# A change to a kernel

A Trainium2 kernel in Tile for eight cores. Each change is traced through the code before it is run; then its result is given, and at the end why.

## The inputs

From the reference program:

~~~python
D_MODEL = 1024
BATCH = 1
SEQ = 256
DEPTH = 2
MIX_WIDTH = D_MODEL
DN_HEAD_DIM = 128
DN_WIDTH = D_MODEL // 2
DN_HEADS = DN_WIDTH // DN_HEAD_DIM
SB_HEAD_DIM = 64
SB_WIDTH = MIX_WIDTH - DN_WIDTH
SB_HEADS = SB_WIDTH // SB_HEAD_DIM
CONV_K = 4
CHUNK = 64
SB_BLOCK = 128
D_FF = 2816
N_EXPERTS = 8
TOP_K = 2
D_FF_EXPERT = 3584
N_DENSE = (DEPTH + 1) // 2
N_MOE = DEPTH // 2
EPS = 1e-6
IN_SPLITS = (DN_WIDTH, DN_WIDTH, DN_WIDTH, DN_WIDTH, DN_HEADS, DN_HEADS, SB_WIDTH, SB_WIDTH, SB_WIDTH)
P_IN = sum(IN_SPLITS)
kernel_name = "hybrid_deltanet_stickbreaking_moe"
_drawn_inputs = setup_float32
def setup_float32(seed: int = 0) -> dict:
    key = jax.random.key(0)
    ks = jax.random.split(key, 19)
    def normal(k, shape, scale):
        return jax.random.normal(k, shape, jnp.float32) * scale
    def gain(k, shape):
        return 1.0 + 0.05 * jax.random.normal(k, shape, jnp.float32)
    x = normal(ks[0], (BATCH, SEQ, D_MODEL), 1.0)
    norm_mix_pre = gain(ks[1], (DEPTH, D_MODEL))
    norm_mix_post = gain(ks[2], (DEPTH, D_MODEL))
    norm_ffn_pre = gain(ks[3], (DEPTH, D_MODEL))
    norm_ffn_post = gain(ks[4], (DEPTH, D_MODEL))
    w_in = normal(ks[5], (DEPTH, D_MODEL, P_IN), D_MODEL ** -0.5)
    conv_w = normal(ks[6], (DEPTH, CONV_K, 3 * DN_WIDTH), CONV_K ** -0.5)
    dn_a_log = jnp.log(jax.random.uniform(ks[7], (DEPTH, DN_HEADS), jnp.float32, 1.0, 16.0))
    dt = jnp.exp(jax.random.uniform(ks[8], (DEPTH, DN_HEADS), jnp.float32, math.log(1e-3), math.log(1e-1)))
    dn_dt_bias = dt + jnp.log(-jnp.expm1(-dt))
    dn_norm_w = gain(ks[9], (DEPTH, DN_HEAD_DIM))
    sb_norm_w = gain(ks[10], (DEPTH, SB_HEAD_DIM))
    w_out = normal(ks[11], (DEPTH, MIX_WIDTH, D_MODEL), MIX_WIDTH ** -0.5)
    ffn_w_gate = normal(ks[12], (N_DENSE, D_MODEL, D_FF), D_MODEL ** -0.5)
    ffn_w_up = normal(ks[13], (N_DENSE, D_MODEL, D_FF), D_MODEL ** -0.5)
    ffn_w_down = normal(ks[14], (N_DENSE, D_FF, D_MODEL), D_FF ** -0.5)
    router_w = normal(ks[15], (N_MOE, D_MODEL, N_EXPERTS), D_MODEL ** -0.5)
    moe_w_gate = normal(ks[16], (N_MOE, N_EXPERTS, D_MODEL, D_FF_EXPERT), D_MODEL ** -0.5)
    moe_w_up = normal(ks[17], (N_MOE, N_EXPERTS, D_MODEL, D_FF_EXPERT), D_MODEL ** -0.5)
    moe_w_down = normal(ks[18], (N_MOE, N_EXPERTS, D_FF_EXPERT, D_MODEL), D_FF_EXPERT ** -0.5)
    return {"x": x, "norm_mix_pre": norm_mix_pre, "norm_mix_post": norm_mix_post,
            "norm_ffn_pre": norm_ffn_pre, "norm_ffn_post": norm_ffn_post, "w_in": w_in,
            "conv_w": conv_w, "dn_a_log": dn_a_log, "dn_dt_bias": dn_dt_bias, "dn_norm_w": dn_norm_w,
            "sb_norm_w": sb_norm_w, "w_out": w_out, "ffn_w_gate": ffn_w_gate, "ffn_w_up": ffn_w_up,
            "ffn_w_down": ffn_w_down, "router_w": router_w, "moe_w_gate": moe_w_gate,
            "moe_w_up": moe_w_up, "moe_w_down": moe_w_down}
def setup_float32(seed=0):
    import zlib
    import numpy as np
    out = dict(_drawn_inputs(seed))
    spreads = {}
    factors = {}
    for name, (base, spread) in spreads.items():
        noise = np.random.default_rng([zlib.crc32(name.encode()), seed]).standard_normal(out[name].shape)
        drawn = base * np.exp(spread * noise) if base else spread * noise
        out[name] = __import__('jax').numpy.asarray(drawn.astype(out[name].dtype))
    for name, factor in factors.items():
        out[name] = (out[name] * factor).astype(out[name].dtype)
    return out
def setup_inputs():
    return {k: jnp.asarray(v).astype(jnp.bfloat16) for k, v in setup_float32(0).items()}
~~~

## The kernel

This version passes the check below. Parts that the changes do not touch are left out, as marked.

~~~python
import math
from concourse import mybir
import concourse.bass as bass
from concourse.kernels.custom_comms.mesh import tile_mesh_einops_device
A = mybir.AluOpType
F = mybir.ActivationFunctionType
BF = mybir.dt.bfloat16
HF = mybir.dt.float16
FP = mybir.dt.float32
I32 = mybir.dt.int32
SYNC = mybir.DependencyInfo(mybir.DependencyClass.Sync, mybir.DependencyReason.DATA)
MESH = ("core_a", "core_b", "hbm")
GROUPS = [list(range(8))]
T = 256
D = 1024
NEG = -30000.0
EPS = 1e-6
FF = 3584
HSCALE = 1.0 / 16.0
def input_shard_spec():
    return {
        "ffn_w_gate": (None, None, MESH),
        "ffn_w_up": (None, None, MESH),
        "ffn_w_down": (None, MESH, None),
        "moe_w_gate": (None, MESH, None, None),
        "moe_w_up": (None, MESH, None, None),
        "moe_w_down": (None, MESH, None, None),
    }
class Kernel:
    def __init__(self, tc, ins, outs):
        self.tc, self.nc, self.ins, self.out = tc, tc.nc, ins, outs[0]
        self.uid = 0
    def nm(self, base):
        self.uid += 1
        return f"{base}_{self.uid}"
    TAGS = {
# ... lines 37 to 40 left out
    def sb(self, tag, shape, dt, pool=None):
        return (pool or self.mix).tile(shape, dt, name=self.nm(tag), tag=self.TAGS.get(tag, tag) if pool is None else tag)
    def ps(self, shape=(128, 512), dt=FP):
        return self.psum.tile(list(shape), dt, name=self.nm("ps"), tag="ps")
    def mm(self, out, lhsT, rhs, start, stop):
        return self.nc.tensor.matmul(out, lhsT, rhs, start=start, stop=stop)
    def warm(self, n, rhs):
        k, cols = rhs.partition_size(), rhs.free_size()
        for _ in range(n):
            self.mm(self.scr[:, 0:cols], self.ident16[0:k], rhs, True, True)
    def act(self, out, in_, func, **kw):
        return self.nc.scalar.activation(out=out, in_=in_, func=func, **kw)
    def tt(self, out, a, b, op, eng=None):
        return (eng or self.nc.vector).tensor_tensor(out=out, in0=a, in1=b, op=op)
    def ts(self, out, a, s1, s2, op0, op1=None, eng=None):
        kw = dict(out=out, in0=a, scalar1=s1, scalar2=s2, op0=op0)
        if op1 is not None:
            kw["op1"] = op1
        return (eng or self.nc.vector).tensor_scalar(**kw)
    def stt(self, out, a, s, b, op0, op1):
        return self.nc.vector.scalar_tensor_tensor(out=out, in0=a, scalar=s, in1=b, op0=op0, op1=op1)
    def cp(self, out, in_, eng=None):
        return (eng or self.nc.vector).tensor_copy(out=out, in_=in_)
    def a2a(self, out, in_):
        tile_mesh_einops_device(self.tc, out, in_, rearrange="R p S f -> S p R f", replica_groups=GROUPS)
    def ag(self, out, in_):
        tile_mesh_einops_device(self.tc, out, in_, repeat="R p f -> S p R f", replica_groups=GROUPS)
    def queue_moe(self):
        wg, wu, wd = (self.ins[k][0, 0] for k in ("moe_w_gate", "moe_w_up", "moe_w_down"))
        q = []
        half = FF // 2
        for h in range(2):
            for k in range(8):
                for dst, src in ((self.mg, wg), (self.mu, wu)):
                    t = dst[k][h]
                    if t is not None:
                        q.append((lambda t=t: t[:], src[k * 128:(k + 1) * 128, h * half:(h + 1) * half]))
        self.pref = [x for x in q if x[0] is not None]
    def queue_late(self, pool):
        wu, wd = (self.ins[k][0, 0] for k in ("moe_w_up", "moe_w_down"))
        half = FF // 2
        for k in self.late_up:
            self.mu[k][1] = pool.tile([128, half], BF, name=f"mu{k}_1")
            self.pref.append((lambda t=self.mu[k][1]: t[:], wu[k * 128:(k + 1) * 128, half:]))
        self.md = [pool.tile([128, 1024], BF, name=f"md{k}") for k in range(28)]
        for k in range(28):
            self.pref.append((lambda t=self.md[k]: t[:], wd[k * 128:(k + 1) * 128, :]))
    def prefetch(self, n, anchor=None):
        for _ in range(min(n, len(self.pref))):
            dst, src = self.pref.pop(0)
            i = self.nc.sync.dma_start(out=dst(), in_=src)
            if anchor is not None:
                self.tc.add_manual_dep(i.ins, anchor.ins.name, SYNC, reason="prefetch pacing")
    def load_win(self, l):
        nc, big = self.nc, self.big
        w = big.tile([128, 8, 578], BF, name=f"win{l}", tag="win")
# ... lines 97 to 110 left out
    def load_wout(self, l, anchor=None):
        w = self.big.tile([128, 8, 1024], BF, name=f"wout{l}", tag="wout")
        src = self.ins["w_out"][l]
        for o in (0, 64):
            d = self.nc.sync.dma_start(out=w[o:o + 64], in_=src[8 * o:8 * o + 512, :].rearrange("(r p) n -> p r n", p=64))
            if anchor is not None:
                self.tc.add_manual_dep(d.ins, anchor.ins.name, SYNC, reason="prefetch pacing")
        return w
    def constants(self):
        nc, c = self.nc, self.const
        g = nc.gpsimd
        def t(name, n, dt):
            return c.tile([128, n], dt, name=name, tag=name)
# ... lines 124 to 130 left out
        nc.vector.memset(zerof[:], 0.0)
        def sel(out, in_, cmp, fill, step=1, base=0, cm=-1, pat=None):
            g.affine_select(out=out, in_=in_, pattern=pat or [[step, 128]], compare_op=cmp, fill=fill, base=base,
                            channel_multiplier=cm)
        self.identf = t("identf", 128, FP)
        sel(self.identf[:], onef[:], A.is_equal, 0.0)
        self.ident = t("ident", 128, BF)
        g.tensor_copy(out=self.ident[:], in_=self.identf[:])
        self.ident16 = t("ident16", 128, HF)
# ... lines 140 to 172 left out
    def params(self):
        nc, ins = self.nc, self.ins
        prn = self.const.tile([64, 128], BF, name="prn", tag="prn")
# ... lines 176 to 178 left out
        ad = self.const.tile([128, 2, 8], BF, name="ad", tag="ad")
# ... lines 180 to 182 left out
        self.prm = self.const.tile([128, 96], FP, name="prmT", tag="prmT")
# ... lines 184 to 186 left out
    def params2(self):
        nc, ins = self.nc, self.ins
        prm = self.const.tile([128, 128], BF, name="prm", tag="prm")
# ... lines 190 to 200 left out
    def params3(self, prm):
# ... lines 202 to 205 left out
        self.ad = self.const.tile([128, 2, 2], FP, name="adc", tag="adc")
# ... lines 207 to 209 left out
        self.negA = self.const.tile([128, 2], FP, name="negA", tag="negA")
# ... lines 211 to 213 left out
    def make_diag(self, l, eng):
        dq = self.const.tile([128, 4, 128], BF, name=f"dq{l}", tag=f"dq{l}")
        dk = self.const.tile([128, 4, 128], BF, name=f"dk{l}", tag=f"dk{l}")
        dv = self.const.tile([64, 4, 64], BF, name=f"dv{l}", tag=f"dv{l}")
        r = 4 * l
        for t, n, o in ((dk, 128, 72), (dq, 128, 64), (dv, 64, 80)):
            for j in range(4):
                self.ts(t[:, j, :], self.ident[0:n, 0:n], self.prm[0:n, o + r + j:o + r + j + 1], None, A.mult, eng=eng)
        return dq, dk, dv
    def rsqrt(self, out, in_, scale=1.0, post=None):
        t = self.sb("rsq%d" % in_.free_size(), [128, in_.free_size()], FP)
        n = in_.partition_size()
        self.act(t[0:n], in_, F.Ln, bias=self.eps[0:n, 0:1], scale=scale)
        return self.act(out, t[0:n], F.Exp, scale=-0.5)
    def colnorm(self, y):
        sq = self.sb("nsq", [128, 8, 32], BF)
        self.act(sq[:], y, F.Square)
        p = self.ps()
        for c in range(8):
            self.mm(p[:, 0:32], self.ones[:], sq[:, c, :], c == 0, c == 7)
        if self.scr is not None:
            self.warm(5, sq[:].rearrange("p c t -> p (c t)"))
        r = self.sb("nr", [128, 32], FP)
        self.rsqrt(r[:], p[:, 0:32], scale=1.0 / D)
        return r
    def wvec(self, row):
        return self.prm[:, row:row + 8].unsqueeze(2).to_broadcast([128, 8, 32])
    def residual(self, y, l, row):
        r = self.colnorm(y)
        yw = self.sb("yw", [128, 8, 32], FP)
        self.tt(yw[:], y, self.wvec(row + 8 * l), A.mult)
        self.tt(yw[:], yw[:], r[:].unsqueeze(1).to_broadcast([128, 8, 32]), A.mult)
        self.tt(self.x[:], self.x[:], yw[:], A.add)
    def prenorm(self, l, row, pool=None):
        r = self.colnorm(self.x[:])
        xw = self.sb("xw", [128, 8, 32], FP)
        self.tt(xw[:], self.x[:], self.wvec(row + 8 * l), A.mult)
        h = self.sb("hs", [128, 8, 32], HF, pool)
        self.tt(h[:], xw[:], r[:].unsqueeze(1).to_broadcast([128, 8, 32]), A.mult)
        return h
    def residual_prenorm(self, *a):
        with self.tc.manual_schedule(engines={mybir.EngineType.DVE}):
            return self.residual_prenorm_body(*a)
    def residual_prenorm_body(self, y, l, row, l2, row2, pool=None):
        b3 = [128, 8, 32]
        def colsum(p, src):
            for c in range(8):
                self.mm(p, self.ones[:], src[:, c, :], c == 0, c == 7)
# ... lines 262 to 295 left out
        h = self.sb("hs", b3, HF, pool)
# ... lines 297 to 301 left out
    def gather_h(self, h):
        hr = self.sb("hr", [128, 8, 8, 32], HF)
        self.warm(10, h[:].rearrange("p c t -> p (c t)"))
        self.ag(hr[:].rearrange("p r c t -> p r (c t)"), h[:].rearrange("p c t -> p (c t)"))
        return (lambda c: hr[:, :, c, :]), hr
    def relayout(self, hr, pool=None):
        hc = self.sb("hc", [128, 8, 8, 32], HF, pool)
        v = hr[:].rearrange("p r c t -> p c r t")
        self.cp(hc[:, 0:5], v[:, 0:5])
        self.act(hc[:, 5:8], v[:, 5:8], F.Copy)
        return hc[:].rearrange("p c r t -> p c (r t)")
    def mixer(self, *a):
        E = mybir.EngineType
        with self.tc.manual_schedule(engines={E.PE, E.DVE}):
            return self.mixer_body(*a)
    def mixer_body(self, l, w, hmov, hstat, loads):
        nc, mm = self.nc, self.mm
        V, S, G = nc.vector, nc.scalar, nc.gpsimd
        dq, dk, dv = self.diag[l]
        def bc2(m):
            return m[:].unsqueeze(1).to_broadcast([128, 2, 128])
        def v2(ap):
            return ap.rearrange("p (b n) -> p b n", b=2)
        def tok(ap):
            return ap.rearrange("p (s t) -> p s t", s=8)
        def proj(out, off):
            for c in range(8):
                last = mm(out, w[:, c, off:off + 128], hmov(c), c == 0, c == 7)
            return last
# ... lines 331 to 336 left out
        def sig(n, tag, shape):
            e = self.sb(tag, shape, FP)
            def step(i, src=None):
                if i == 0:
                    self.act(e[:], src, F.Exp, scale=-1.0)
                elif i == 1:
                    self.act(e[:], e[:], F.Ln, bias=1.0)
                else:
                    return self.act(e[:], e[:], F.Exp, scale=-1.0)
            return e, step
# ... lines 347 to 411 left out
        ngc = self.sb("ngc", [128, 2], FP)
        self.ts(ngc[:], pgn[:, 0:2], -1.0, None, A.mult)
        ekn, nstep = sig(1, "ekn", [128, 256])
        nstep(0, pkn[:, 0:256])
# ... lines 416 to 435 left out
        bk = self.sb("bk", [128, 2], FP)
        self.ts(bk[:], pgn[:, 4:6], EPS, None, A.add)
        V.reciprocal(out=bk[:], in_=bk[:])
        self.tt(bk[:], bk[:], beta[:], A.mult)
        Nd = self.sb("Nd", [128, 2, 128], HF)
        for b in range(2):
            sl = slice(128 * b, 128 * b + 128)
            self.stt(Nd[:, b], pG[:, sl], bk[:, b:b + 1], Dn[:, sl], A.mult, A.mult)
        self.cp(cq[:, 0, 4:260], pq[:, 0:256])
        lk = self.sb("lk", [128, 2], FP)
        self.act(lk[:], pgn[:, 4:6], F.Ln, bias=self.eps[:, 0:1])
        self.act(za[:], za[:], F.Exp, scale=-1.0)
        self.act(za[:], za[:], F.Ln, bias=1.0)
        P = self.sb("P1", [128, 2, 128], HF)
        self.tt(P[:], Nd[:], bc2(self.ident16), A.add, eng=G)
        pvz = self.scrpool.tile([128, 512], FP, name=self.nm("pvz"), tag="scr")
        for c in range(4):
# ... lines 453 to 456 left out
        for b in range(2):
            nc.tensor.transpose(pM[:, 128 * b:128 * b + 128], Nd[:, b], self.ident16[:])
        for c in range(4, 8):
            mm(pvz[:, 0:256], w[:, c, 256:384], hmov(c), False, c == 7)
        Md = self.sb("Md", [128, 2, 128], HF)
        self.cp(Md[:], v2(pM[:, 0:256]))
        base = self.sb("base", [128, 5, 2], FP)
        G.memset(base[:], 0.0)
        self.cp(base[:, 1, :], gg[:, 2:4])
        self.tt(base[:, 3, :], pgn[:, 2:4], ngc[:], A.add)
        self.cp(base[:, 4, :], pgn[:, 0:2])
        arg = self.sb("arg", [128, 5, 2], FP)
        self.tt(arg[:], self.cf[:].unsqueeze(2).to_broadcast([128, 5, 2]), lk[:].unsqueeze(1).to_broadcast([128, 5, 2]), A.mult)
        anc = self.tt(arg[:], arg[:], base[:], A.add)
        self.prefetch(loads[1] + loads[2], anc)
        sc = self.sb("sc", [128, 5, 2], FP)
        self.act(sc[:], arg[:], F.Exp)
        evs = [lambda o, i: self.act(o, i, F.Copy), self.cp]
        def level(n, parts, evac):
            out = self.sb(f"lv{n}", [128, 2, parts[0]], HF)
            for b in range(2):
                p = self.ps()
                parts[1](b, p)
                evac[b](out[:, b], p[:, 0:parts[0]])
            return out
        def lv1(b, p):
            mm(p[:, 0:128], Md[:, b], Nd[:, b], True, True)
            mm(p[:, 128:256], Nd[:, b], Md[:, b], True, True)
# ... lines 485 to 491 left out
        na = self.sb("na", [128, 2], FP)
        self.ts(na[:], sc[:, 1, :], -1.0, None, A.mult)
        R = self.sb("R", [128, 2, 192], HF)
        for b in range(2):
            self.ts(R[:, b, 0:128], kn[:, 128 * b:128 * b + 128], sc[:, 4, b:b + 1], None, A.mult, eng=G)
        Do = self.sb("Do", [128, 256], FP)
        self.tt(v2(Do[:]), v2(Di[:]), bc2(self.mNoff), A.mult)
        No = self.sb("No", [128, 2, 128], HF)
        for b in range(2):
            sl = slice(128 * b, 128 * b + 128)
            self.stt(No[:, b], pG[:, sl], bk[:, b:b + 1], Do[:, sl], A.mult, A.mult)
        self.cp(cv[:, 4:260], pvz[0:64, 0:256])
        pcv = self.ps()
        def lv2(b, p):
            N2, M2 = L1[:, b, 0:128], L1[:, b, 128:256]
            mm(p[:, 0:128], M2, N2, True, True)
            mm(p[:, 128:256], N2, M2, True, True)
            mm(p[:, 256:384], M2, P[:, b], True, False)
            mm(p[:, 256:384], self.ident16[:], P[:, b], False, True)
        L2 = level(2, (384, lv2), evs)
        for b in range(2):
# ... lines 513 to 520 left out
        s = self.sb("sps", [128, 384], HF)
        self.tt(s[:], zr[:], za[:], A.add)
        kd = self.sb("kd", [128, 2, 128], HF)
        for b in range(2):
            self.ts(kd[:, b, :], kn[:, 128 * b:128 * b + 128], sc[:, 3, b:b + 1], None, A.mult, eng=G)
        pr = self.ps()
        def lv3(b, p):
            N4, M4, P2 = L2[:, b, 0:128], L2[:, b, 128:256], L2[:, b, 256:384]
            mm(p[:, 0:128], N4, M4, True, True)
            mm(p[:, 128:256], M4, P2, True, False)
            mm(p[:, 128:256], self.ident16[:], P2, False, True)
        L3 = level(3, (256, lv3), evs)
        mm(pr[:, 0:256], self.revtri[:], s[:, 0:256], True, False)
        mm(pr[:, 128:256], self.ones[:], s[:, 256:384], False, False)
        mm(pr[:, 0:256], nskT[:, 0:128], sqT[:], False, False)
        mm(pr[:, 0:128], self.ident[:], self.spos[:], False, True)
        mm(pr[:, 256:384], self.revtri[:], s[:, 256:384], True, False)
        mm(pr[:, 256:384], nskT[:, 128:256], sqT[:, 128:256], False, False)
        mm(pr[:, 256:384], self.ident[:], self.spos[:], False, True)
        qs = self.sb("qs", [128, 256], HF)
        self.tt(qs[:], pcq[:, 0:256], eq[:], A.mult)
        sqq = self.sb("sqq", [128, 256], BF)
        self.tt(sqq[:], qs[:], qs[:], A.mult, eng=G)
        ev, vstep = sig(3, "ev", [128, 128])
        ez, zstep = sig(4, "ez", [64, 256])
        vstep(0, pcv[:, 0:128])
# ... lines 547 to 551 left out
        vs = self.sb("vs", [128, 128], FP)
        self.tt(vs[:], pcv[:, 0:128], ev[:], A.mult)
        for b in range(2):
            self.ts(R[:, b, 128:192], vs[:, 64 * b:64 * b + 64], sc[:, 0, b:b + 1], None, A.mult)
        pMo = self.ps((128, 1024), HF)
        for b in range(2):
            nc.tensor.transpose(pMo[:, 128 * b:128 * b + 128], No[:, b], self.ident16[:])
        psq = self.ps()
        Mo = self.sb("Mo", [128, 2, 128], HF)
        self.act(Mo[:], v2(pMo[:, 0:256]), F.Copy)
        def lv4(b, p):
            M8, P3 = L3[:, b, 0:128], L3[:, b, 128:256]
            mm(p[:, 0:128], M8, P3, True, False)
            mm(p[:, 0:128], self.ident16[:], P3, False, True)
        X = level(4, (128, lv4), evs)
        mm(psq[:, 0:256], self.ones[:], sqq[:], True, True)
        W = self.sb("W", [128, 384], HF)
        self.act(W[:], pr[:, 0:384], F.Exp, scale=-1.0)
        def lv5(b, p):
            mm(p[:, 0:128], Mo[:, b], X[:, b], True, True)
            mm(p[:, 128:256], X[:, b], Mo[:, b], True, True)
            mm(p[:, 256:448], X[:, b], R[:, b], True, True)
# ... lines 574 to 582 left out
        zw = self.sb("zw", [64, 256], FP)
        pb = self.ps()
        mm(pb[64:128, 0:256], svn[:, 0, :], W[:, 0:256], True, False)
        mm(pb[64:128, 128:256], svn[:, 1, :], W[:, 256:384], False, True)
        def lv6(b, p):
            EN, EM, R1 = L5[:, b, 0:128], L5[:, b, 128:256], L5[:, b, 256:448]
            mm(p[:, 0:128], EM, EN, True, True)
            mm(p[:, 128:320], EN, R1, True, False)
            mm(p[:, 128:320], self.ident16[:], R1, False, True)
        L6 = level(6, (320, lv6), evs)
        self.stt(zw[:], pvz[64:128, 0:256], self.prm[64:128, 90 + l:91 + l], ez[:], A.mult, A.mult)
# ... lines 594 to 601 left out
        for b in range(2):
            E2, R2 = L6[:, b, 0:128], L6[:, b, 128:320]
            pu, pw = self.ps(), self.ps()
            mm(pu[:, 0:64], E2, R2[:, 128:192], True, False)
            mm(pu[:, 0:64], self.ident16[:], R2[:, 128:192], False, True)
            mm(pw[:, 0:128], R2[:, 0:128], E2, True, False)
            mm(pw[:, 0:128], R2[:, 0:128], self.ident16[:], False, True)
            if b == 0:
                self.ts(vn[0:64, 0, :], pu[0:64, 0:64], sc[0:64, 1, b:b + 1], None, A.mult)
                self.ts(u[64:128, b], pu[64:128, 0:64], sc[64:128, 1, b:b + 1], None, A.mult)
            else:
                self.ts(u[:, b], pu[:, 0:64], sc[:, 1, b:b + 1], None, A.mult)
            self.act(wT[:, b], pw[:, 0:128], F.Copy)
        osq = self.sb("osq", [128, 256], BF)
        S16s = []
        S32 = None
        po = None
        def out(n):
            b, hh = n // 2, n % 2
            r = slice(64 * hh, 64 * hh + 64)
            o = po[0:64, 64 * hh:64 * hh + 64]
            q = slice(0, 64 + 64 * hh)
            mm(o, vn[q, b, :], aT[q, b, 64 * hh:64 * hh + 64], True, n == 0)
            if n:
                mm(o, S16s[n - 1][:], qd[:, 64 * n:64 * n + 64], False, True)
        def tk(ap):
            return ap.rearrange("p (s t) -> p s t", s=4)
        def finish(b):
            sl = slice(128 * b, 128 * b + 128)
            self.act(osq[0:64, sl], po[0:64, 0:128], F.Square)
            self.tt(send[0:64, 4 * b:4 * b + 4, 0, :], tk(po[0:64, 0:128]), tk(zw[:, sl]), A.mult)
            pos = self.ps()
            mm(pos[0:64, 0:128], self.ones[0:64, 0:64], osq[0:64, sl], True, True)
            self.act(send[0:64, 4 * b:4 * b + 4, 1, :], tk(pos[0:64, 0:128]), F.Copy)
        for n in range(4):
            b, hh = n // 2, n % 2
# ... lines 638 to 640 left out
            if n:
                pvn = self.ps()
                mm(pvn[:, 0:64], wT[:, b], S16s[-1][:], True, True)
                if n != 2:
                    out(n - 1)
                anc = self.stt(vn[r, b, :], pvn[r, 0:64], na[r, b:b + 1], u[r, b, :], A.mult, A.add)
                if n == 1:
                    self.prefetch(loads[3], anc)
            if n < 3:
# ... lines 650 to 655 left out
                if n == 0:
                    self.cp(S16[:], pS[:, 0:64])
                    self.cp(Sn[:], pS[:, 0:64])
                else:
                    gl = eB[:, 64 * n + 63:64 * n + 64]
                    self.stt(S16[:], S32[:], gl, pS[:, 0:64], A.mult, A.add)
                    if n < 2:
                        self.stt(Sn[:], S32[:], gl, pS[:, 0:64], A.mult, A.add)
                S32 = Sn
                S16s.append(S16)
# ... lines 666 to 668 left out
            if n == 0:
                self.act(osq[64:128], pb[64:128, 0:256], F.Square)
                mm(pb[64:128, 256:512], self.ones[64:128, 0:64], osq[64:128], True, True)
                rb = self.sb("rb", [128, 256], FP)
                t = self.sb("rbt", [128, 256], FP)
                self.act(t[64:128], pb[64:128, 256:512], F.Ln, bias=self.eps[64:128, 0:1], scale=1.0 / 64)
                self.act(rb[64:128], t[64:128], F.Exp, scale=-0.5)
            if n == 1:
                finish(0)
                self.stt(send[64:128, :, 0, :], tok(pb[64:128, 0:256]), self.prm[64:128, 88 + l:89 + l], tok(rb[64:128]), A.mult, A.mult)
            if n == 3:
                out(3)
                finish(1)
        self.scr = self.scrpool.tile([128, 512], FP, name=self.nm("scr"), tag="scr")
        self.warm(9, osq[:])
        return send
    def outproj(self, l, send, w):
# ... lines 686 to 688 left out
        r5 = recv[0:64].rearrange("p (j e) a t -> p j e a t", e=2)
        self.anchor = self.tt(ss[:], r5[:, :, 0, 1, :], r5[:, :, 1, 1, :], A.add)
        rs = self.sb("ors", [64, 4, 32], FP)
        lt = self.sb("olt", [64, 128], FP)
        self.act(lt[:], ss[:].rearrange("p j t -> p (j t)"), F.Ln, bias=self.eps[0:64, 0:1], scale=1.0 / 128)
        self.act(rs[:].rearrange("p j t -> p (j t)"), lt[:], F.Exp, scale=-0.5)
        pm = self.sb("pm", [128, 8, 32], HF)
        self.act(pm[64:128], recv[64:128, :, 0, :], F.Copy)
        p5 = pm[0:64].rearrange("p (j e) t -> p j e t", e=2)
        for e in range(2):
            self.tt(p5[:, :, e, :], r5[:, :, e, 0, :], rs[:], A.mult)
        py = self.ps()
# ... lines 701 to 704 left out
    def ffn(self, wg, wu, wd, hmov, started):
        nc = self.nc
        nc.scalar.preload_act_table_set("silu_and_others")
        hid = self.sb("hid", [128, 3, 256], HF)
        for j in range(3):
            n = 128 if j < 2 else 96
            p = self.ps()
            for i, w in ((0, wg), (1, wu)):
# ... lines 713 to 718 left out
            self.act(sg[0:n], p[0:n, 0:256], F.Silu)
            self.stt(hid[0:n, j, :], p[0:n, 256:512], HSCALE, sg[0:n], A.mult, A.mult)
        nc.scalar.preload_act_table_set("natural_log_exp_and_others")
        part = self.sb("part", [128, 8, 8, 32], HF)
        for c in range(8):
            p = self.ps()
            for j in range(3):
                n = 128 if j < 2 else 96
                self.mm(p[:, 0:256], wd[0:n, j, 128 * c:128 * c + 128], hid[0:n, j, :], j == 0, j == 2)
            i_ = p[:, 0:256].rearrange("p (s t) -> p s t", s=8)
            if c % 2:
                self.act(part[:, :, c, :], i_, F.Copy)
            else:
                self.cp(part[:, :, c, :], i_)
        return part
    def reduce_scatter(self, part, rr, scale, pool=None):
        self.a2a(rr, part)
        if self.scr is not None:
            self.warm(10, part[:, 7, :])
        p = self.ps()
        ident = self.ident16 if scale == 1.0 else self.id16s
        for r in range(8):
            last = self.mm(p[:, 0:256], ident[:], rr[:, r], r == 0, r == 7)
        self.anchor = last
        return p[:, 0:256].rearrange("p (c t) -> p c t", c=8)
    def moe(self, *a):
        E = mybir.EngineType
        with self.tc.manual_schedule(engines={E.PE, E.DVE}):
            return self.moe_body(*a)
    def moe_body(self, h, pool, psum):
        nc, tc, mm = self.nc, self.tc, self.mm
        V, S, G = nc.vector, nc.scalar, nc.gpsimd
        def sb(tag, shape, dt):
            return self.sb(tag, shape, dt, pool)
        self.queue_late(pool)
        t14 = pool.tile([128, 7168], BF, name="t14a", tag="t14")
        hr = t14[:, 0:2048].bitcast(HF).rearrange("p (r c t) -> p r c t", r=8, c=8)
        self.ag(t14[:, 0:2048].bitcast(HF).rearrange("p (r f) -> p r f", r=8), h[:].rearrange("p c t -> p (c t)"))
        self.prefetch(2, self.anchor)
        gu = [psum.tile([128, 2, 256], FP, name=f"gu{i}") for i in range(3)]
        yp = [psum.tile([128, 2, 256], FP, name=f"yp{i}") for i in range(4)]
        misc = psum.tile([128, 512], FP, name="misc")
        for t in gu[0:2]:
            V.memset(t[:], 0.0)
        V.memset(gu[2][:], 0.0)
        self.scr = yp[3][:].rearrange("p a n -> p (a n)")
        self.warm(5, h[:].rearrange("p c t -> p (c t)"))
        lg = misc[:, 0:18].rearrange("p (b e) -> p b e", b=2)
        hc = t14[:, 2048:4096].bitcast(HF).rearrange("p (c r t) -> p c r t", c=8, r=8)
        v = hr.rearrange("p r c t -> p c r t")
        self.prefetch(100, self.cp(hc[:, 0:5], v[:, 0:5]))
        self.act(hc[:, 5:8], v[:, 5:8], F.Copy)
        hc = t14[:, 2048:4096].bitcast(HF).rearrange("p (c t) -> p c t", c=8)
        def hs(c, b):
            return hc[:, c, 128 * b:128 * b + 128]
        for b in range(2):
            for c in range(8):
                mm(lg[:, b, :], hs(c, b), self.rw[:, c, :], c == 0, c == 7)
        ls = sb("ls", [128, 2, 9], FP)
        self.cp(ls[:], lg)
        m8 = sb("m8", [128, 2, 8], FP)
        for b in range(2):
            V.max(out=m8[:, b, :], in_=ls[:, b, 0:8])
        own = ls[:, :, 8]
        selh = sb("selh", [128, 2], BF)
        self.tt(selh[:], own, m8[:, :, 1], A.is_ge)
        ptr = [yp[i][:].rearrange("p a n -> p (a n)").bitcast(HF) for i in range(2)]
        hn = t14[:, 4096:6144].bitcast(HF).rearrange("p (b d) -> p b d", b=2)
        for c in range(8):
            nc.tensor.transpose(ptr[0][:, 128 * c:128 * c + 128], hs(c, 0), self.ident16[:])
        mm(misc[:, 32:33], self.stri[:], selh[:, 0:1], True, True)
        mm(misc[:, 33:34], self.stri[:], selh[:, 1:2], True, False)
        mm(misc[:, 33:34], self.ones[:], selh[:, 0:1], False, True)
        mm(misc[:, 34:35], self.ones[:], selh[:, 0:1], True, False)
        mm(misc[:, 34:35], self.ones[:], selh[:, 1:2], False, True)
        for c in range(8):
            nc.tensor.transpose(ptr[1][:, 128 * c:128 * c + 128], hs(c, 1), self.ident16[:])
        d = sb("rd", [128, 2, 2], FP)
        sel = sb("sel", [128, 2], FP)
        self.tt(sel[:], own, m8[:, :, 1], A.is_ge)
        self.tt(d[:, 0, :], own, m8[:, :, 0], A.subtract)
        self.tt(d[:, 1, :], m8[:, :, 1], m8[:, :, 0], A.subtract)
        self.act(hn[:, 0, 0:512], ptr[0][:, 0:512], F.Copy)
        self.cp(hn[:, 0, 512:1024], ptr[0][:, 512:1024])
        pos = sb("pos", [128, 3], FP)
        self.cp(pos[:], misc[:, 32:35])
        Pm = sb("Pm", [128, 2, 256], HF)
        for b in range(2):
            self.ts(Pm[:, b, :], self.iota[:], pos[:, b:b + 1], sel[:, b:b + 1], A.is_equal, A.mult)
        self.act(hn[:, 1, 0:512], ptr[1][:, 0:512], F.Copy)
        self.act(hn[:, 1, 512:1024], ptr[1][:, 512:1024], F.Copy)
        ed = sb("red", [128, 2, 2], FP)
        self.act(ed[:], d[:], F.Exp)
        S.preload_act_table_set("silu_and_others")
        cnt = sb("cnt", [1, 1], I32)
        self.ts(cnt[:], pos[0:1, 2:3], 1.0, 256.0, A.max, A.min)
        xg = sb("xg", [128, 8, 256], BF)
        order = (2, 3, 0, 1)
        gate = sb("gate", [128, 2], FP)
        self.ts(ed[:, 1, :], ed[:, 1, :], 1.0, None, A.add)
        V.reciprocal(out=ed[:, 1, :], in_=ed[:, 1, :])
        self.tt(gate[:], ed[:, 0, :], ed[:, 1, :], A.mult)
        self.tt(gate[:], gate[:], sel[:], A.mult)
        for c in range(8):
            yb = yp[order[c // 2]]
            o = yb[:, c % 2, :]
            for b in range(2):
                mm(o, hn[:, b, 128 * c:128 * c + 128], Pm[:, b, :], b == 0, b == 1)
            if c in (1, 3):
                self.cp(xg[:, c - 1:c + 1, :], yb[:])
            elif c == 5:
                self.act(xg[:, c - 1:c + 1, :], yb[:], F.Copy)
            elif c == 6:
                self.cp(xg[:, 6, :], yb[:, 0])
            elif c == 7:
                self.act(xg[:, 7, :], yb[:, 1], F.Copy)
        Pg = sb("Pg", [128, 2, 256], BF)
        for b in range(2):
            self.ts(Pg[:, b, :], self.iota[:], pos[:, b:b + 1], gate[:, b:b + 1], A.is_equal, A.mult)
        reg = nc.tensor.shape_register(0)
        n = nc.tensor.value_load(cnt[0:1, 0:1], min_val=1, max_val=256)
        nc.tensor.move_shape([reg], [[(1, n)]])
        def dyn(ap):
            return ap.shape_from_register(reg)
        t14 = pool.tile([128, 7168], BF, name="t14b", tag="t14")
        hid = t14[:].rearrange("p (f n) -> p f n", f=28)
        PT = sb("PT", [128, 2, 256], BF)
        for f in range(28):
            t = gu[f % 3]
            h, o = f // 14, (f % 14) * 128
            for i, ws in ((0, self.mg), (1, self.mu)):
                for k in range(8):
                    mm(dyn(t[:, i, :]), ws[k][h][:, o:o + 128], dyn(xg[:, k, :]), k == 0, k == 7)
            sg = pool.tile([128, 256], BF, name=f"msg{f}", tag=f"msg{f % 3}")
            self.act(sg[:], t[:, 0, :], F.Silu)
            self.tt(hid[:, f, :], t[:, 1, :], sg[:], A.mult)
            if f == 2:
                zero = sb("zero", [1, 128], BF)
                V.memset(zero[:], 0.0)
                for t in yp:
                    mm(t[:].rearrange("p a n -> p (a n)"), zero[:], xg[0:1, 0:2, :].rearrange("p c t -> p (c t)"), True, False)
            if f == 4:
                mb = misc[:].bitcast(BF)
                for q in range(2):
                    for b in range(2):
                        nc.tensor.transpose(mb[:, 256 * q + 128 * b:256 * q + 128 * b + 128], Pg[:, b, 128 * q:128 * q + 128], self.ident[:])
                self.cp(PT[:], mb[:, 0:512].rearrange("p (q n) -> p q n", q=2))
        S.preload_act_table_set("natural_log_exp_and_others")
        def down(c, f):
            mm(dyn(yp[c // 2][:, c % 2, :]), self.md[f][:, 128 * c:128 * c + 128], dyn(hid[:, f, :]), False, f == 27 and c % 2 == 1)
        self.mw_close()
        fin = self.open_fin()
        xnat = self.xnat = self.sb("xn32", [32, 1024], FP, fin)
        for i in range(2):
            pb = misc if i else gu[1][:].rearrange("p a n -> p (a n)")
            for c in range(4):
                nc.tensor.transpose(pb[0:32, 128 * c:128 * c + 128], self.x[:, 4 * i + c, :], self.identf[:])
            self.cp(xnat[:, 512 * i:512 * i + 512], pb[0:32])
        fo = 22
        for f in range(fo):
            for c in range(8):
                down(c, f)
        yT = self.sb("xg", [128, 8, 256], BF, pool)
        t4 = self.sb("mtail", [128, 6144], BF, fin)
        yn = t4[:, 0:2048].rearrange("p (q d) -> p q d", q=2)
        part = t4[:, 2048:4096].bitcast(HF).rearrange("p (s c t) -> p s c t", s=8, c=8)
        ev = [lambda o, i: self.act(o, i, F.Copy), self.cp]
        for i in range(6):
            if i < 4:
                for f in range(fo, 28):
                    for e in range(2):
                        down(2 * i + e, f)
                for e in range(2):
                    ev[e](yT[:, 2 * i + e, :], yp[i][:, e, :])
            if 1 <= i < 5:
                j = i - 1
                pb = gu[i % 2][:].rearrange("p a n -> p (a n)").bitcast(BF)
                for e in range(2):
                    for q in range(2):
                        nc.tensor.transpose(pb[:, 256 * q + 128 * e:256 * q + 128 * e + 128], yT[:, 2 * j + e, 128 * q:128 * q + 128], self.ident[:])
                for q in range(2):
                    ev[q](yn[:, q, 256 * j:256 * j + 256], pb[:, 256 * q:256 * q + 256])
            if i >= 2:
                j = i - 2
                for e in range(2):
                    c = 2 * j + e
                    o = (gu[2][:].rearrange("p a n -> p (a n)"), misc)[e][:, 0:256]
                    for q in range(2):
                        mm(o, yn[:, q, 128 * c:128 * c + 128], PT[:, q, :], q == 0, q == 1)
                    ev[e](part[:, :, c, :], o.rearrange("p (s t) -> p s t", s=8))
        self.scr = yp[3][:].rearrange("p a n -> p (a n)")
        return t4[:, 2048:4096].bitcast(HF).rearrange("p (s f) -> p s f", s=8), t4[:, 4096:6144].bitcast(HF).rearrange("p (r f) -> p r f", r=8), fin
    def run(self):
        tc, nc, ins = self.tc, self.nc, self.ins
        self.pid_s = nc.sync.partition_id()
        self.pid_g = nc.gpsimd.partition_id()
        self.late_up = list(range(8))
        with tc.manual_schedule(engines={mybir.EngineType.Activation}), tc.tile_pool(name="const", bufs=1) as self.const:
            mw_cm = tc.tile_pool(name="mw", bufs=1, side="right")
            mw = mw_cm.__enter__()
            def wt(n, k, h):
                if n == "mu" and h == 1 and k in self.late_up:
                    return None
                return mw.tile([128, FF // 2], BF, name=f"{n}{k}_{h}")
            self.mg = [[wt("mg", k, h) for h in range(2)] for k in range(8)]
            self.mu = [[wt("mu", k, h) for h in range(2)] for k in range(8)]
            with (
                tc.tile_pool(name="big", bufs=1) as self.big,
                tc.tile_pool(name="mix", bufs=1) as self.mix,
                tc.tile_pool(name="scr", bufs=1, space=bass.MemoryType.PSUM) as self.scrpool,
                tc.tile_pool(name="ps", bufs=7, space=bass.MemoryType.PSUM) as self.psum,
            ):
                h = self.front()
            with (
                tc.tile_pool(name="moe", bufs=1, reuse_waits="tile") as pool,
                tc.tile_pool(name="ps2", bufs=1, space=bass.MemoryType.PSUM, reuse_waits="tile") as ps2,
            ):
                self.mw_close = lambda: mw_cm.__exit__(None, None, None)
                fin_cm = tc.tile_pool(name="fin", bufs=1, side="right", reuse_waits="tile")
                self.open_fin = fin_cm.__enter__
                part, rr, fin = self.moe(h, pool, ps2)
                self.tail(part, rr, fin, ps2)
                fin_cm.__exit__(None, None, None)
    def front(self):
        tc, nc, ins = self.tc, self.nc, self.ins
        xn = self.sb("xn", [128, 2, 1024], BF)
        for b in range(2):
            nc.scalar.dma_start(out=xn[:, b, :], in_=ins["x"][0, 128 * b:128 * b + 128, :])
        nc.scalar.preload_act_table_set("natural_log_exp_and_others")
        self.constants()
# ... lines 949 to 954 left out
        self.act(junk[:], xn[:, 0, :], F.Square, accum_out=ssx[:, 0:1])
        nc.vector.tensor_tensor_reduce(out=junk2[:], in0=xn[:, 1, :], in1=xn[:, 1, :], scale=1.0, scalar=0.0, op0=A.mult, op1=A.add,
                                       accum_out=ssx[:, 1:2])
        r0 = self.sb("r0", [128, 2], FP)
        self.rsqrt(r0[:], ssx[:], scale=1.0 / D)
        xs = self.sb("xs", [128, 2, 1024], HF)
        self.ts(xs[:, 0, :], xn[:, 0, :], r0[:, 0:1], None, A.mult)
        self.act(xs[:, 1, :], xn[:, 1, :], F.Copy, scale=r0[:, 1:2])
        hT = self.sb("hr", [128, 8, 256], HF)
        for q in range(4):
            pt = self.ps((128, 1024), HF)
            for c in range(2):
                for b in range(2):
                    cc = 2 * q + c
                    nc.tensor.transpose(pt[:, 256 * c + 128 * b:256 * c + 128 * b + 128], xs[:, b, 128 * cc:128 * cc + 128], self.ident16[:])
            for i in range(2):
                cc = 2 * q + i
                if q % 2 == 0:
                    self.act(hT[:, cc, :], pt[:, 256 * i:256 * i + 256], F.Copy, scale=self.prm[:, cc:cc + 1])
                else:
                    self.ts(hT[:, cc, :], pt[:, 256 * i:256 * i + 256], self.prm[:, cc:cc + 1], None, A.mult)
        xo = self.sb("xo", [32, 1024], BF)
        nc.sync.dma_start(out=xo[:], in_=ins["x"][0, bass.ds(self.pid_s * 32, 32), :])
        self.params3(prm)
        rwt = self.const.tile([128, 8, 9], BF, name="rw", tag="rw")
# ... lines 980 to 984 left out
        wg = self.big.tile([128, 8, 352], BF, name="fwg", tag="fwg")
        wu = self.big.tile([128, 8, 352], BF, name="fwu", tag="fwu")
        wd = self.big.tile([128, 3, 1024], BF, name="fwd", tag="fwd")
# ... lines 988 to 993 left out
        for c in range(8):
            nc.tensor.transpose(px[:, 32 * c:32 * c + 32], xo[:, 128 * c:128 * c + 128], self.ident[0:32, 0:32])
        self.x = self.sb("xT", [128, 8, 32], FP, self.const)
        self.cp(self.x[:], px[:, 0:256].rearrange("p (c t) -> p c t", c=8))
        send = self.mixer(0, w_in, lambda c: hT[:, c, :], lambda c, b: hT[:, c, 128 * b:128 * b + 128], (5, 0, 0, 0))
        w_in = self.load_win(1)
# ... lines 1000 to 1004 left out
        def started(inst):
            self.w_out1 = self.load_wout(1, inst)
            self.prefetch(2, inst)
        part = self.ffn(wg, wu, wd, hmov, started)
        w_out = self.w_out1
        rr = self.sb("rr", [128, 8, 256], HF)
        y = self.reduce_scatter(part[:].rearrange("p s c t -> p s (c t)"), rr[:], 1.0 / HSCALE)
        self.prefetch(2, self.anchor)
        h = self.residual_prenorm(y, 0, 48, 1, 0)
# ... lines 1014 to 1019 left out
        onef = self.const.tile([128, 128], FP, name="onef2", tag="onef2")
        nc.vector.memset(onef[:], 1.0)
        self.stri = self.const.tile([128, 128], BF, name="stri", tag="stri")
        nc.gpsimd.affine_select(out=self.stri[:], in_=onef[:], pattern=[[1, 128]], compare_op=A.is_gt, fill=0.0, base=0,
                                channel_multiplier=-1)
        self.iota = self.const.tile([128, 256], FP, name="iota", tag="iota")
        nc.gpsimd.iota(self.iota[:], pattern=[[1, 256]], base=0, channel_multiplier=0, allow_small_or_imprecise_dtypes=True)
        return h
    def tail(self, *a):
        E = mybir.EngineType
        with self.tc.manual_schedule(engines={E.PE, E.DVE}):
            self.tail_body(*a)
    def tail_body(self, part, rr, pool, ps2):
        nc = self.nc
        sb0 = self.sb
        self.sb = lambda tag, shape, dt, p=None: sb0(tag, shape, dt, p or pool)
        banks = iter(("gu0", "gu1", "gu2"))
        self.ps = lambda shape=(128, 512), dt=FP: ps2.tile(list(shape), dt, name=self.nm("psf"), tag=next(banks))
        y = self.reduce_scatter(part, rr, 1.0)
        sq = self.sb("tsq", [128, 8, 32], BF)
        self.act(sq[:], y, F.Square)
# ... lines 1041 to 1046 left out
        for c in range(8):
            nc.tensor.transpose(pt[:, 128 * c:128 * c + 128], yw[:, c, :], self.ident16[:])
        r = self.sb("tr", [32, 1], FP)
        self.rsqrt(r[:], p[0:32, 0:1], scale=1.0 / D)
        xn = self.sb("xnat", [32, 1024], BF)
        self.stt(xn[:], pt[:], r[:, 0:1], self.xnat[:], A.mult, A.add)
        xa = pool.tile([128, 8192], BF, name="xall", tag="xall")[0:32].rearrange("p (r d) -> p r d", r=8)
        self.ag(xa, xn[:])
        nc.sync.dma_start(out=self.out[0].rearrange("(r t) d -> t r d", t=32), in_=xa)
def kernel(tc, ins, outs):
    Kernel(tc, ins, outs).run()
~~~

## The check

Each version is built for the chip and then run in the instruction-level simulator with its race detector on. The run must end, and the outputs must be finite and agree with the reference within bounds. A version can fail by a data race, a semaphore race, a deadlock, NaN or inf, wrong values, a read of memory that it has not written, or a refusal by the build. The simulator fills memory that was never written with NaN and refuses most reads of bytes that still belong to an earlier tile. Tile gives a tile its slot at its first write; tiles of one tag take their slots in the order in which the code first writes them, while other ready work may be reordered; a deadlock over slots is found when the kernel is built. The race detector takes semaphore waits and drains, with what follows from them, as order. Queue order serves between TensorE's matmuls and transposes, except in the row-tile case below; on another engine it does not order a compute instruction's write after an earlier compute instruction's read, whatever the distance. It also counts as data races, when nothing orders them, two engines on one PSUM bank and 32-partition quadrant, reads included; two matmuls from different row tiles of one tiling mode into one bank and quadrant; and two Pool instructions in which different Q7 cores both read or both write the same 16 partitions, the cores being counted from each operand's start partition. A wait on an engine's compute instruction covers its earlier compute instructions. Most reads of SBUF or PSUM bytes last written under another tensor's name are refused, padding included.

## Change 1, to the kernel above

~~~diff
--- before.py
+++ after.py
@@ -762,7 +762,7 @@
             V.memset(t[:], 0.0)
         V.memset(gu[2][:], 0.0)
         self.scr = yp[3][:].rearrange("p a n -> p (a n)")
-        self.warm(5, h[:].rearrange("p c t -> p (c t)"))
+        self.warm(12, h[:].rearrange("p c t -> p (c t)"))
         lg = misc[:, 0:18].rearrange("p (b e) -> p b e", b=2)
         hc = t14[:, 2048:4096].bitcast(HF).rearrange("p (c r t) -> p c r t", c=8, r=8)
         v = hr.rearrange("p r c t -> p c r t")
@@ -782,7 +782,9 @@
         own = ls[:, :, 8]
         selh = sb("selh", [128, 2], BF)
         self.tt(selh[:], own, m8[:, :, 1], A.is_ge)
-        ptr = [yp[i][:].rearrange("p a n -> p (a n)").bitcast(HF) for i in range(2)]
+        def half(t, dt):
+            return t[:].rearrange("p a n -> p (a n)").bitcast(dt)
+        ptr = [half(yp[i], HF) for i in range(3)]
         hn = t14[:, 4096:6144].bitcast(HF).rearrange("p (b d) -> p b d", b=2)
         for c in range(8):
             nc.tensor.transpose(ptr[0][:, 128 * c:128 * c + 128], hs(c, 0), self.ident16[:])
@@ -792,46 +794,46 @@
         mm(misc[:, 34:35], self.ones[:], selh[:, 0:1], True, False)
         mm(misc[:, 34:35], self.ones[:], selh[:, 1:2], False, True)
         for c in range(8):
-            nc.tensor.transpose(ptr[1][:, 128 * c:128 * c + 128], hs(c, 1), self.ident16[:])
+            nc.tensor.transpose(ptr[1 + c // 4][:, 128 * (c % 4):128 * (c % 4) + 128], hs(c, 1), self.ident16[:])
         d = sb("rd", [128, 2, 2], FP)
         sel = sb("sel", [128, 2], FP)
         self.tt(sel[:], own, m8[:, :, 1], A.is_ge)
         self.tt(d[:, 0, :], own, m8[:, :, 0], A.subtract)
         self.tt(d[:, 1, :], m8[:, :, 1], m8[:, :, 0], A.subtract)
-        self.act(hn[:, 0, 0:512], ptr[0][:, 0:512], F.Copy)
-        self.cp(hn[:, 0, 512:1024], ptr[0][:, 512:1024])
+        self.act(hn[:, 0, :], ptr[0], F.Copy)
+        self.act(hn[:, 1, 0:512], ptr[1][:, 0:512], F.Copy)
         pos = sb("pos", [128, 3], FP)
         self.cp(pos[:], misc[:, 32:35])
         Pm = sb("Pm", [128, 2, 256], HF)
         for b in range(2):
             self.ts(Pm[:, b, :], self.iota[:], pos[:, b:b + 1], sel[:, b:b + 1], A.is_equal, A.mult)
-        self.act(hn[:, 1, 0:512], ptr[1][:, 0:512], F.Copy)
-        self.act(hn[:, 1, 512:1024], ptr[1][:, 512:1024], F.Copy)
+        self.cp(hn[:, 1, 512:1024], ptr[2][:, 0:512])
+        self.warm(3, h[:].rearrange("p c t -> p (c t)"))
         ed = sb("red", [128, 2, 2], FP)
         self.act(ed[:], d[:], F.Exp)
         S.preload_act_table_set("silu_and_others")
         cnt = sb("cnt", [1, 1], I32)
         self.ts(cnt[:], pos[0:1, 2:3], 1.0, 256.0, A.max, A.min)
         xg = sb("xg", [128, 8, 256], BF)
-        order = (2, 3, 0, 1)
         gate = sb("gate", [128, 2], FP)
-        self.ts(ed[:, 1, :], ed[:, 1, :], 1.0, None, A.add)
-        V.reciprocal(out=ed[:, 1, :], in_=ed[:, 1, :])
-        self.tt(gate[:], ed[:, 0, :], ed[:, 1, :], A.mult)
-        self.tt(gate[:], gate[:], sel[:], A.mult)
         for c in range(8):
-            yb = yp[order[c // 2]]
-            o = yb[:, c % 2, :]
+            yb = yp[(3, 2, 0, 1)[c // 2]] if c < 7 else None
+            o = yb[:, c % 2, :] if c < 7 else misc[:, 0:256]
             for b in range(2):
                 mm(o, hn[:, b, 128 * c:128 * c + 128], Pm[:, b, :], b == 0, b == 1)
-            if c in (1, 3):
+            if c in (1, 5):
                 self.cp(xg[:, c - 1:c + 1, :], yb[:])
-            elif c == 5:
+            elif c == 3:
                 self.act(xg[:, c - 1:c + 1, :], yb[:], F.Copy)
             elif c == 6:
-                self.cp(xg[:, 6, :], yb[:, 0])
+                self.cp(xg[:, 6, :], o)
             elif c == 7:
-                self.act(xg[:, 7, :], yb[:, 1], F.Copy)
+                self.act(xg[:, 7, :], o, F.Copy)
+            if c == 1:
+                self.ts(ed[:, 1, :], ed[:, 1, :], 1.0, None, A.add)
+                V.reciprocal(out=ed[:, 1, :], in_=ed[:, 1, :])
+                self.tt(gate[:], ed[:, 0, :], ed[:, 1, :], A.mult)
+                self.tt(gate[:], gate[:], sel[:], A.mult)
         Pg = sb("Pg", [128, 2, 256], BF)
         for b in range(2):
             self.ts(Pg[:, b, :], self.iota[:], pos[:, b:b + 1], gate[:, b:b + 1], A.is_equal, A.mult)
@@ -852,11 +854,6 @@
             sg = pool.tile([128, 256], BF, name=f"msg{f}", tag=f"msg{f % 3}")
             self.act(sg[:], t[:, 0, :], F.Silu)
             self.tt(hid[:, f, :], t[:, 1, :], sg[:], A.mult)
-            if f == 2:
-                zero = sb("zero", [1, 128], BF)
-                V.memset(zero[:], 0.0)
-                for t in yp:
-                    mm(t[:].rearrange("p a n -> p (a n)"), zero[:], xg[0:1, 0:2, :].rearrange("p c t -> p (c t)"), True, False)
             if f == 4:
                 mb = misc[:].bitcast(BF)
                 for q in range(2):
@@ -864,48 +861,63 @@
                         nc.tensor.transpose(mb[:, 256 * q + 128 * b:256 * q + 128 * b + 128], Pg[:, b, 128 * q:128 * q + 128], self.ident[:])
                 self.cp(PT[:], mb[:, 0:512].rearrange("p (q n) -> p q n", q=2))
         S.preload_act_table_set("natural_log_exp_and_others")
+        acc = [yp[c // 2][:, c % 2, :] for c in range(7)] + [gu[1][:, 0, :]]
         def down(c, f):
-            mm(dyn(yp[c // 2][:, c % 2, :]), self.md[f][:, 128 * c:128 * c + 128], dyn(hid[:, f, :]), False, f == 27 and c % 2 == 1)
+            mm(dyn(acc[c]), self.md[f][:, 128 * c:128 * c + 128], dyn(hid[:, f, :]), f == 0 and (c % 2 == 0 or c == 7),
+               f == 27 and (c % 2 == 1 or c == 6))
+        fo = 18
+        for f in range(fo):
+            for c in range(8):
+                down(c, f)
         self.mw_close()
         fin = self.open_fin()
         xnat = self.xnat = self.sb("xn32", [32, 1024], FP, fin)
         for i in range(2):
-            pb = misc if i else gu[1][:].rearrange("p a n -> p (a n)")
+            pb = misc if i else gu[2][:].rearrange("p a n -> p (a n)")
             for c in range(4):
                 nc.tensor.transpose(pb[0:32, 128 * c:128 * c + 128], self.x[:, 4 * i + c, :], self.identf[:])
             self.cp(xnat[:, 512 * i:512 * i + 512], pb[0:32])
-        fo = 22
-        for f in range(fo):
-            for c in range(8):
-                down(c, f)
         yT = self.sb("xg", [128, 8, 256], BF, pool)
         t4 = self.sb("mtail", [128, 6144], BF, fin)
         yn = t4[:, 0:2048].rearrange("p (q d) -> p q d", q=2)
         part = t4[:, 2048:4096].bitcast(HF).rearrange("p (s c t) -> p s c t", s=8, c=8)
         ev = [lambda o, i: self.act(o, i, F.Copy), self.cp]
-        for i in range(6):
-            if i < 4:
-                for f in range(fo, 28):
-                    for e in range(2):
-                        down(2 * i + e, f)
-                for e in range(2):
-                    ev[e](yT[:, 2 * i + e, :], yp[i][:, e, :])
-            if 1 <= i < 5:
-                j = i - 1
-                pb = gu[i % 2][:].rearrange("p a n -> p (a n)").bitcast(BF)
-                for e in range(2):
-                    for q in range(2):
-                        nc.tensor.transpose(pb[:, 256 * q + 128 * e:256 * q + 128 * e + 128], yT[:, 2 * j + e, 128 * q:128 * q + 128], self.ident[:])
+        def D(cs, e):
+            for f in range(fo, 28):
+                for c in cs:
+                    down(c, f)
+            if len(cs) == 2:
+                ev[e](yT[:, cs[0]:cs[0] + 2, :], yp[cs[0] // 2][:])
+            else:
+                ev[e](yT[:, cs[0], :], acc[cs[0]])
+        def TR(cs, t, e):
+            pb = half(t, BF)
+            m = len(cs)
+            for i, c in enumerate(cs):
                 for q in range(2):
-                    ev[q](yn[:, q, 256 * j:256 * j + 256], pb[:, 256 * q:256 * q + 256])
-            if i >= 2:
-                j = i - 2
-                for e in range(2):
-                    c = 2 * j + e
-                    o = (gu[2][:].rearrange("p a n -> p (a n)"), misc)[e][:, 0:256]
-                    for q in range(2):
-                        mm(o, yn[:, q, 128 * c:128 * c + 128], PT[:, q, :], q == 0, q == 1)
-                    ev[e](part[:, :, c, :], o.rearrange("p (s t) -> p s t", s=8))
+                    nc.tensor.transpose(pb[:, 128 * (m * q + i):128 * (m * q + i) + 128], yT[:, c, 128 * q:128 * q + 128], self.ident[:])
+            ev[e](yn[:, :, 128 * cs[0]:128 * cs[0] + 128 * m], pb[:, 0:256 * m].rearrange("p (q d) -> p q d", q=2))
+        def SC(cs, o, e):
+            for i, c in enumerate(cs):
+                for q in range(2):
+                    mm(o[:, 256 * i:256 * i + 256], yn[:, q, 128 * c:128 * c + 128], PT[:, q, :], q == 0, q == 1)
+            m = len(cs)
+            ev[e](part[:, :, cs[0]:cs[0] + m, :], o[:, 0:256 * m].rearrange("p (c s t) -> p s c t", c=m, s=8))
+        D((0, 1), 0)
+        D((2, 3), 1)
+        TR((0, 1), gu[0], 1)
+        D((4, 5), 0)
+        TR((2, 3), gu[2], 0)
+        SC((0, 1), misc[:], 1)
+        D((6,), 0)
+        D((7,), 1)
+        TR((4, 5), gu[0], 1)
+        SC((2, 3), half(yp[0], FP), 0)
+        TR((6,), gu[2], 0)
+        TR((7,), yp[1], 1)
+        SC((4, 5), misc[:], 0)
+        SC((6,), half(yp[0], FP), 1)
+        SC((7,), half(yp[2], FP), 0)
         self.scr = yp[3][:].rearrange("p a n -> p (a n)")
         return t4[:, 2048:4096].bitcast(HF).rearrange("p (s f) -> p s f", s=8), t4[:, 4096:6144].bitcast(HF).rearrange("p (r f) -> p r f", r=8), fin
     def run(self):
~~~

### Trace

1. Hunks in order.
- `warm(5)` becomes `warm(12)`: more scratch matmuls into `yp[3]`, columns 0:256.
- `ptr` now has three views, `yp[0..2]` as HF [128,1024]. The batch-1 transposes go to `ptr[1 + c // 4]`, columns `128 * (c % 4)`.
- `hn` evacuations are redistributed and `warm(3)` is added.
- The gather uses banks (3,2,0,1), with c=7 going to `misc[:, 0:256]`. The gate arithmetic moves inside the loop at c == 1.
- The `zero` matmuls over all four `yp` banks are removed.
- `acc` is new: `yp[c // 2][:, c % 2]` for c<7, and `gu[1][:, 0]` for c=7. Start and stop flags change, `fo` is 18, and the xnat transposes use `gu[2]` after the down loop.
- The tail becomes `D`, `TR`, `SC` with pair evacuations.

2. Do the added warms hurt? `self.scr` is `yp[3]` flattened and `rhs` is 256 wide, so they write yp[3] columns 0:256. `warm(3)` comes before gather c=0, which overwrites yp[3][:,0,:] with start True on the same queue. At that point `h` is still the argument: `h, o = f // 14` comes later. The warm output is not consumed. Where `h` is allocated is in left-out lines, but the all-gather and the earlier warm read it too.

3. Transposes. `ptr[0]` receives 8 x 128 HF columns, 2048 bytes, which is all of yp[0]. `ptr[1]` receives c=0..3 at columns 0, 128, 256, 384, so HF 0:512, bytes 0..1023, fp32 columns 0:256. `ptr[2]` likewise gets c=4..7 in bytes 0..1023 of yp[2]. The readers match: `hn[:,0,:]` takes all of ptr[0], `hn[:,1,0:512]` takes `ptr[1][:, 0:512]`, `hn[:,1,512:1024]` takes `ptr[2][:, 0:512]`. Every read column was written. Each run is unit step and even, so the 2-byte transpose words land at their own addresses.

4. Gather, c by c. c=0,1 write yp[3] halves 0,1. c=2,3 write yp[2] halves 0,1. c=4,5 write yp[0] halves 0,1. c=6 writes yp[1] half 0. c=7 writes misc[:,0:256]. Second-half groups start True after the first half's group has finished, so clearing the bits harms nothing: data stays. The evacuations at c=1,3,5 read complete banks and those at c=6,7 read one half each. misc's earlier contents, lg and the counts, were copied into `ls` and `pos` earlier in the code, and Tile tracks those reads. `gate` is finished before `Pg`; `ed[:,0,:]` is complete from the Exp.

5. Which `yp` halves have been fully written by now? yp[0]: both. yp[2]: both, through c=2,3. yp[3]: both, through c=0,1. yp[1]: half 0 by ptr[1] and c=6. Half 1 of yp[1], fp32 columns 256:512, has no writer yet: ptr[1] stopped at byte 1023 and c=7 went to misc. The printed memsets cover only `gu[0:2]` and `gu[2]`.

6. The removed block did `mm(t[:]..., zero[:], ..., True, False)` for every t in yp, 512 columns wide. It zeroed every column and set every bit. What depended on it? The down matmuls run at `dyn(...)` width n, the value of `cnt`, while the later copies are 256 wide. Columns n..255 now hold whatever was there before. For halves written by the gather, that is finite old data under the same tile's name; the corresponding slots q>=n in `Pg` are zero because `pos` of a selected token is below the count, so PT multiplies that data by zero. Those halves close on `A.is_equal, A.mult`.

7. Start flags with f=0. c=0 starts True on yp[0], clearing the bank's bits; c=1 with start False finds clear bits and overwrites, as the Trainium skill's PSUM page describes for two groups in one bank with disjoint columns. c=2 and c=3 do the same on yp[1], c=4 and 5 on yp[2]. c=6 starts yp[3] alone; c=7 starts gu[1]. gu[1] columns beyond n are zero from the memset and up-projection writes are also n wide. gu[1] was last used at f=25, before the down loop. The sums are right in columns 0:n, but `first_mm` clears only bits and writes no data outside the output columns.

8. Trip for c=3: `down(3, f)` for f=0..27 writes yp[1][:,1,0:n]. Then `D((2, 3), 1)` runs `ev[1](yT[:, 2:4, :], yp[1][:])`, a VectorE copy of all 512 columns. Columns 256+n..511 have not been written under the name yp1. Could n be 256? The selections are top 2 of 8 experts over 256 tokens: about 512 across eight cores, averaging 64. At most two cores could have 256, so on at least six n is below 256. The read therefore covers unwritten columns.

9. What is in those bytes? The `ps2` pool takes over PSUM that the earlier `scr` and `ps` pools occupied (1 + 7 banks). They hold another tile's data if those were written there, otherwise NaN fill. In both cases it is a read of bytes never written by yp1. No write between closes it: `TR((7,), yp[1], 1)` and the scatter targets come after this copy.

10. Is anything earlier on the path? `D((0, 1), 0)` reads yp[0], fully written in step 4. `hid` multiplies gu tiles whose columns beyond n were memset. The xnat transposes use gu[2], last used at f=26, and misc, whose PT read is tracked by Tile. The moved `mw_close` only delays `fin`. `yT` takes the xg slot after the last up matmul reads it.

11. Remaining places. `TR((0,1), gu[0])` writes 512 BF columns and reads 512; `TR((6,), gu[2])` writes and reads 256. `SC((6,), half(yp[0], FP))` follows the earlier SC copy out of that bank. `SC((7,), half(yp[2], FP))` follows D((4,5)). Their column counts agree: 256·m each. No further fault appears there; tail_body is partly left out.

12. Weighing: the flags, the gather order and the scatter hold. The fault is the loss of the full-width zeroing while gather c=7 no longer fills yp[1]'s second half. It is certain on every schedule on any core with n<256, and is met at the `D((2, 3), 1)` copy. The forecast is a refused read of bytes not written under that tile, with NaN as the nearest alternative.

Verdict before the run: it reads memory that it has not written, or goes out of bounds (chance of passing: 4 in 100).

### Result

The version read memory that it had not written, or went out of bounds.

~~~text
concourse.bass_interp.WorkerFailure: Worker process crashed during simulation: 1 (exit code 1), 2 (exit code 1), 3 (exit code 1), 4 (exit code 1), 5 (exit code 1), 6 (exit code 1), 7 (exit code 1), 8 (exit code 1)
Worker 1 raised RuntimeError: Attempt to read data for psum tensor yp1_1830 (id: 132) accessed memory that's potentially conflicting with
- ps_163_948 (line 44, id: 60)
- ps_278_1484 (line 44, 
~~~

## Trying a fix

Steps 5, 8 and 9 found it: `yp1_1830` is `yp[1]`, read whole by `D((2, 3), 1)`, while `ps_163_948` and `ps_278_1484` are earlier pool tiles on those bytes; the list is cut. A repair can write half 1 beyond `n` columns; one memset before use does so.

~~~diff
--- before.py
+++ after.py
@@ -762,4 +762,5 @@
             V.memset(t[:], 0.0)
         V.memset(gu[2][:], 0.0)
+        V.memset(yp[1][:, 1, :], 0.0)
         self.scr = yp[3][:].rearrange("p a n -> p (a n)")
         self.warm(12, h[:].rearrange("p c t -> p (c t)"))
~~~

The memset gives columns 256:512 of `yp[1]` finite zeros under its own name; neither `ptr[1]` nor gather c=6 touches them, and `down(2, 0)` clears only bits, so `down(3, 0)` still overwrites. The other accumulator halves are covered by the gather or the `gu` memsets. The memset takes the slot earlier and waits only for older users of the bank. What remains is a second fault in the reordered tail that this stop hid. Chance of passing: 88 in 100.

The patched version passed the check.

The run confirms that the gap in half 1 of `yp[1]` was what stopped the version, and the check met no second fault in the reordered tail; the patched version was not run on a chip. It cures the fault: the columns beyond n hold zeros under `yp[1]`'s own name. It adds one more VectorE memset, for which the transposes into `ptr[1]` wait. A full-width zero matmul into `yp[1]` before the down loop would also do (not run).

## Why change 1 failed

The deciding rule, in the check and the message: most reads of bytes last written under another tensor's name are refused, and this copy is one of them. In the kernel before the change, c=6 and c=7 filled both halves of `yp[1]`, and the removed `zero` matmuls rewrote all 512 columns of each bank. On a chip, PT's zero rows cancel finite stale values but not NaN or inf; what the bytes hold is not printed, so harm is unclear (not run).

The trace in hindsight. Step 5 decided it, by finding no writer for the second half of `yp[1]`; step 8 followed it to `D((2, 3), 1)`. Recounted: 8 x 128 fp16 columns are 2048 bytes, four are 1024; 256 tokens times 2 over 8 cores average 64 per core, barring ties. The result settles step 9's doubt between another tile's data and plain fill: the message names `ps` tiles. Steps 2 and 11 each touch left-out lines, on where `h` is allocated and on `tail_body`, and neither carries the verdict. The patched version passed with the flags, the gather order and the scatter unchanged, as step 12 judged them.

To carry over. When a change removes a full-width initialisation of accumulators that are later written at a runtime width but copied at full width, list for each bank half which full-width write remains under that tile's name, and redo the list when one output moves to another bank.
